# A change to a kernel

A Trainium2 kernel in Tile. Each change is traced through the code before it is run; then its result is given, and at the end why.

## The inputs

From the reference program:

~~~python
D_MODEL = 1024
BATCH = 1
SEQ = 2048
DEPTH = 1
CHUNK = 64
Q_BLOCK = 128
SB_HEADS = 16
SB_HEAD_DIM = 64
SB_WIDTH = SB_HEADS * SB_HEAD_DIM
CV_WIDTH = D_MODEL
CV_KERNEL = 31
LN_EPS = 1e-5
DEEPNORM_ALPHA = (2.0 * DEPTH) ** 0.25
DEEPNORM_BETA = (8.0 * DEPTH) ** -0.25
SPLIT_SIZES = (SB_WIDTH, SB_WIDTH, SB_WIDTH, SB_WIDTH, CV_WIDTH, CV_WIDTH, CV_WIDTH, D_MODEL, D_MODEL)
IN_WIDTH = sum(SPLIT_SIZES)
SPLIT_POINTS = tuple(int(i) for i in np.cumsum(SPLIT_SIZES)[:-1])
kernel_name = "stickbreak_conformer_gated_hybrid"
_first_inputs = setup_inputs
_narrow_inputs = setup_inputs
_drawn_inputs = setup_inputs
def setup_inputs(seed: int = 0) -> dict:
    key = jax.random.key(seed)
    ks = jax.random.split(key, 14)
    n = lambda kk, shape: jax.random.normal(kk, shape, dtype=jnp.float32)
    x = n(ks[0], (BATCH, SEQ, D_MODEL))
    ln_in_g = 1.0 + 0.02 * n(ks[1], (D_MODEL,))
    ln_in_b = 0.02 * n(ks[2], (D_MODEL,))
    w_in = n(ks[3], (DEPTH, D_MODEL, IN_WIDTH)) * D_MODEL ** -0.5
    w_sb_proj = n(ks[4], (DEPTH, SB_WIDTH, D_MODEL)) * (SB_WIDTH ** -0.5) * DEEPNORM_BETA
    conv_w = n(ks[5], (DEPTH, CV_KERNEL, CV_WIDTH)) * CV_KERNEL ** -0.5
    conv_b = 0.02 * n(ks[6], (DEPTH, CV_WIDTH))
    conv_ln_g = 1.0 + 0.02 * n(ks[7], (DEPTH, CV_WIDTH))
    conv_ln_b = 0.02 * n(ks[8], (DEPTH, CV_WIDTH))
    w_cv_proj = n(ks[9], (DEPTH, CV_WIDTH, D_MODEL)) * (CV_WIDTH ** -0.5) * DEEPNORM_BETA
    w_out = n(ks[10], (DEPTH, D_MODEL, D_MODEL)) * (D_MODEL ** -0.5) * DEEPNORM_BETA
    ln_post_g = 1.0 + 0.02 * n(ks[11], (DEPTH, D_MODEL))
    ln_post_b = 0.02 * n(ks[12], (DEPTH, D_MODEL))
    return {"x": x, "ln_in_g": ln_in_g, "ln_in_b": ln_in_b, "w_in": w_in,
            "w_sb_proj": w_sb_proj, "conv_w": conv_w, "conv_b": conv_b,
            "conv_ln_g": conv_ln_g, "conv_ln_b": conv_ln_b, "w_cv_proj": w_cv_proj,
            "w_out": w_out, "ln_post_g": ln_post_g, "ln_post_b": ln_post_b}
def setup_inputs(seed=0):
    import zlib
    import numpy as np
    out = dict(_first_inputs(seed))
    spreads = {}
    factors = {'ln_in_b': 2.759,
     'conv_b': 8.0,
     'conv_ln_g': 8.0,
     'conv_ln_b': 8.0,
     'ln_post_g': 2.829,
     'ln_post_b': 2.887}
    for name, (base, spread) in spreads.items():
        noise = np.random.default_rng([zlib.crc32(name.encode()), seed]).standard_normal(out[name].shape)
        drawn = base * np.exp(spread * noise) if base else spread * noise
        out[name] = __import__('jax').numpy.asarray(drawn.astype(out[name].dtype))
    for name, factor in factors.items():
        out[name] = (out[name] * factor).astype(out[name].dtype)
    return out
def setup_inputs(seed=0):
    out = dict(_narrow_inputs(seed))
    wider = {'conv_ln_g': 6.74, 'conv_ln_b': 7.01, 'ln_post_g': 3.18, 'ln_post_b': 3.18}
    for name, times in wider.items():
        mean = out[name].mean()
        out[name] = (mean + times * (out[name] - mean)).astype(out[name].dtype)
    return out
def setup_inputs(seed=0):
    import zlib
    import numpy as np
    out = dict(_drawn_inputs(seed))
    spreads = {}
    factors = {}
    for name, (base, spread) in spreads.items():
        noise = np.random.default_rng([zlib.crc32(name.encode()), seed]).standard_normal(out[name].shape)
        drawn = base * np.exp(spread * noise) if base else spread * noise
        out[name] = __import__('jax').numpy.asarray(drawn.astype(out[name].dtype))
    for name, factor in factors.items():
        out[name] = (out[name] * factor).astype(out[name].dtype)
    return out
~~~

## The kernel

This version passes the check below.

~~~python
from contextlib import ExitStack
import concourse.bass as bass
import concourse.tile as tile
from concourse import mybir
from concourse.masks import make_identity
from concourse._compat import with_exitstack
F32 = mybir.dt.float32
F32R = mybir.dt.float32r
AF = mybir.ActivationFunctionType
ALU = mybir.AluOpType
P = 128
S = 2048
D = 1024
KB = D // P
CH = 512
NCH = S // CH
HALF = 1024
NPAIR = 8
KW = 31
HALO = KW - 1
EPS = 1e-5
ALPHA = 2.0 ** 0.25
QS = 0.125
LOW = 10_000_000
COL_Q, COL_K, COL_V, COL_Z, COL_CV, COL_CG, COL_ZC, COL_GS, COL_GC = [i * D for i in range(9)]
@with_exitstack
def layer_kernel(ctx: ExitStack, tc, x, w_in, w_sb, w_cv, w_out, vecs, cw, rows, out):
    nc = tc.nc
    PS = bass.MemoryType.PSUM
    const = ctx.enter_context(tc.tile_pool(name="const", bufs=1))
    ident = const.tile([P, P], F32, name="ident")
    make_identity(nc, ident)
    ones = const.tile([P, P], F32, name="ones")
    nc.gpsimd.memset(ones, 1.0 / D)
    vec = const.tile([P, 5, KB], F32, name="vec")
    nc.sync.dma_start(out=vec, in_=vecs)
    g_in, b_in, c_b, c_g, c_lb = (vec[:, i, :] for i in range(5))
    cwt = const.tile([P, KB, KW], F32, name="cwt")
    nc.sync.dma_start(out=cwt, in_=cw)
    mhalf = const.tile([P, 1], F32, name="mhalf")
    nc.gpsimd.memset(mhalf, -0.5)
    mrs = const.tile([P, S // P, 2], F32, name="mrs")
    def dram(shape, dt, name):
        return tc.dram_tile(shape, dt, name=name)
    def spill(dst, src, eng=None):
        if src.dtype == F32R:
            src = src.bitcast(F32)
        if dst.dtype == F32R:
            dst = dst.bitcast(F32)
        (eng or nc.sync).dma_start(out=dst, in_=src)
    asb = {}
    acv = {}
    gat = {}
    mdr = {}
    for c in range(NCH):
        for m in range(KB):
            for e in ("h", "l"):
                asb[c, m, e] = dram([P, CH], F32R, f"asb{c}_{m}{e}")
                acv[c, m, e] = dram([P, CH], F32R, f"acv{c}_{m}{e}")
                mdr[c, m, e] = dram([P, CH], F32R, f"mdr{c}_{m}{e}")
            for e in ("s", "c", "z"):
                gat[c, m, e] = dram([P, CH], F32, f"gat{c}_{m}{e}")
    kdr = {(i, c, a): dram([P, CH], F32R, f"kdr{i}_{c}_{a}") for i in range(NPAIR) for c in (2, 3) for a in (0, 1)}
    vdr = {(i, c): dram([P, 4, 256], F32R, f"vdr{i}_{c}") for i in range(NPAIR) for c in (2, 3)}
    ydr = {(h, m): dram([P, HALF], F32, f"ydr{h}_{m}") for h in (0, 1) for m in range(KB)}
    ydr2 = {(h, m): dram([P, HALF], F32, f"ydq{h}_{m}") for h in (0, 1) for m in range(KB)}
    def load_w(pool, src, col):
        wv = src.rearrange("(kb p) n -> p kb n", p=P)
        hi = pool.tile([P, KB, P], F32R, name="whi", bufs=2)
        lo = pool.tile([P, KB, P], F32R, name="wlo", bufs=2)
        for g in range(2):
            ks = slice(g * 4, g * 4 + 4)
            raw = pool.tile([P, 4, P], F32, name="wraw", bufs=2)
            nc.sync.dma_start(out=raw, in_=wv[:, ks, col:col + P])
            nc.scalar.activation(hi[:, ks], raw, AF.Copy)
            nc.vector.tensor_tensor(out=lo[:, ks], in0=raw, in1=hi[:, ks].bitcast(F32), op=ALU.subtract)
        return hi, lo
    def mm3(ps, wh, wl, xh, xl):
        n = 0
        for kb in range(KB):
            for a, b in ((wh, xh), (wh, xl), (wl, xh)):
                nc.tensor.matmul(ps, lhsT=a[:, kb], rhs=b[:, kb], start=(n == 0), stop=(n == 3 * KB - 1))
                n += 1
    with ExitStack() as st:
        xa = st.enter_context(tc.tile_pool(name="xa", bufs=2))
        wp = st.enter_context(tc.tile_pool(name="wp", bufs=2))
        kv = st.enter_context(tc.tile_pool(name="kv", bufs=2))
        sg_p = st.enter_context(tc.tile_pool(name="sg", bufs=2))
        at = st.enter_context(tc.tile_pool(name="at", bufs=2))
        big_p = st.enter_context(tc.tile_pool(name="big", bufs=3))
        cs_p = st.enter_context(tc.tile_pool(name="cs", bufs=2))
        sm = st.enter_context(tc.tile_pool(name="sm", bufs=8))
        mm_p = st.enter_context(tc.tile_pool(name="mmp", bufs=2, space=PS))
        lg_p = st.enter_context(tc.tile_pool(name="lgp", bufs=2, space=PS))
        tp_p = st.enter_context(tc.tile_pool(name="tpp", bufs=3, space=PS))
        pv_p = st.enter_context(tc.tile_pool(name="pvp", bufs=1, space=PS))
        dd = at.tile([P, 642], F32, name="dd", bufs=1)
        nc.gpsimd.memset(dd, 0.0)
        nc.vector.tensor_copy(out=dd[:, 1:129], in_=ident)
        nbs = [at.tile([P, CH + 1], F32, name=f"nb{i}", bufs=1) for i in range(2)]
        for t in nbs:
            nc.gpsimd.memset(t[:, 0:1], 1.0)
        nbi = [0]
        halo = at.tile([P, KB, HALO], F32, name="halo", bufs=1)
        def big():
            return big_p.tile([P, HALF + 32], F32, name="big")
        def f5():
            return sg_p.tile([P, CH], F32, name="f5", bufs=3)
        def tpt():
            return tp_p.tile([P, CH], F32, name="tp")
        xt = {}
        def rsqrt_eps(dst, var, n):
            nc.gpsimd.tensor_scalar(out=dst, in0=var, scalar1=EPS, scalar2=None, op0=ALU.add)
            nc.gpsimd.tensor_tensor(out=dst, in0=dst, in1=mhalf.to_broadcast([P, n]), op=ALU.pow)
        def prep(c):
            xh = xa.tile([P, KB, CH], F32R, name="xh")
            xl = xa.tile([P, KB, CH], F32R, name="xl")
            xt[c] = (xh, xl)
            for hf in range(2):
                xs = []
                for j in (0, 1):
                    rb = c * 4 + hf * 2 + j
                    xr = big()[:, :D]
                    nc.sync.dma_start(out=xr, in_=x[rb * P:(rb + 1) * P, :])
                    bs = sm.tile([P, 2, 6], F32, name="bs")
                    for q in range(2):
                        nc.vector.bn_stats(out=bs[:, q], in_=xr[:, q * CH:(q + 1) * CH])
                    nc.vector.bn_aggr(out=mrs[:, rb], in_=bs)
                    rsqrt_eps(mrs[:, rb, 1:2], mrs[:, rb, 1:2], 1)
                    nc.vector.tensor_scalar(out=xr, in0=xr, scalar1=mrs[:, rb, 0:1], scalar2=mrs[:, rb, 1:2],
                                            op0=ALU.subtract, op1=ALU.mult)
                    xs.append(xr)
                for kp in range(KB // 2):
                    tp = tpt()
                    f = f5()
                    for q in range(2):
                        kb = kp * 2 + q
                        for j in range(2):
                            nc.tensor.transpose(out=tp[:, (q * 2 + j) * P:(q * 2 + j + 1) * P],
                                                in_=xs[j][:, kb * P:(kb + 1) * P], identity=ident)
                    for q in range(2):
                        kb = kp * 2 + q
                        nc.scalar.activation(f[:, q * 256:q * 256 + 256], tp[:, q * 256:q * 256 + 256], AF.Identity,
                                             scale=g_in[:, kb:kb + 1], bias=b_in[:, kb:kb + 1])
                    fv = f.rearrange("p (q r) -> p q r", q=2)
                    hs = slice(hf * 256, hf * 256 + 256)
                    ks = slice(kp * 2, kp * 2 + 2)
                    nc.scalar.activation(xh[:, ks, hs], fv, AF.Copy)
                    nc.vector.tensor_tensor(out=xl[:, ks, hs], in0=fv, in1=xh[:, ks, hs].bitcast(F32), op=ALU.subtract)
        def proj(col, h, use):
            wh, wl = load_w(wp, w_in, col)
            for c in (2 * h + 1, 2 * h):
                ps = mm_p.tile([P, CH], F32, name="mm")
                mm3(ps, wh, wl, *xt[c])
                use(c, ps)
        qd, ql, k2, v2, sz = {}, {}, {}, {}, {}
        def split(ps, hi, lo):
            nc.scalar.activation(hi, ps, AF.Copy)
            nc.vector.tensor_tensor(out=lo, in0=ps, in1=hi.bitcast(F32), op=ALU.subtract)
        def use_q(i):
            def use(c, ps):
                hi = sg_p.tile([P, CH], F32R, name="sh", bufs=2)
                lo = kv.tile([P, CH], F32R, name="ql", bufs=3)
                split(ps, hi, lo)
                ql[i, c] = lo
                for a in range(2):
                    t = kv.tile([P, CH], F32R, name="qd", bufs=5)
                    qd[i, c, a] = t
                    for b in range(2):
                        spill(t[b * 64:b * 64 + 64], hi[a * 64:a * 64 + 64])
            return use
        def use_k(i):
            def use(c, ps):
                hi = sg_p.tile([P, CH], F32R, name="sh", bufs=2)
                lo = sg_p.tile([P, CH], F32R, name="sl", bufs=2)
                split(ps, hi, lo)
                for a in range(2):
                    t = kv.tile([P, CH], F32R, name="k2", bufs=8)
                    k2[i, c, a] = t
                    spill(t[a * 64:a * 64 + 64], hi[a * 64:a * 64 + 64])
                    spill(t[64 - a * 64:128 - a * 64], lo[a * 64:a * 64 + 64])
                    if c >= 2:
                        spill(kdr[i, c, a], t)
            return use
        def use_v(i):
            def use(c, ps):
                s = f5()
                nc.scalar.activation(s, ps, AF.Copy)
                tp = tpt()
                for j in range(4):
                    nc.tensor.transpose(out=tp[:, j * P:(j + 1) * P], in_=s[:, j * P:(j + 1) * P], identity=ident)
                t = kv.tile([P, 4, 256], F32R, name="v2", bufs=4)
                tv = t.rearrange("p b (x d) -> p b x d", d=64)
                pv = tp.rearrange("p (b x d) -> p b x d", b=4, d=64)
                nc.scalar.activation(tv[:, :, 0::3, :], pv, AF.Copy)
                nc.vector.tensor_tensor(out=tv[:, :, 1:3, :], in0=pv, in1=tv[:, :, 0::3, :].bitcast(F32), op=ALU.subtract)
                v2[i, c] = t
                if c >= 2:
                    spill(vdr[i, c], t)
            return use
        def silu(ps, dst):
            s = f5()
            nc.scalar.activation(s, ps, AF.Sigmoid)
            nc.vector.tensor_tensor(out=dst, in0=ps, in1=s, op=ALU.mult)
        def use_z(i):
            def use(c, ps):
                t = sg_p.tile([P, CH], F32, name="sz", bufs=2)
                silu(ps, t)
                sz[i, c] = t
            return use
        def reload_kv(i):
            for c in (2, 3):
                for a in range(2):
                    t = kv.tile([P, CH], F32R, name="k2", bufs=8)
                    spill(t, kdr[i, c, a])
                    k2[i, c, a] = t
                t = kv.tile([P, 4, 256], F32R, name="v2", bufs=4)
                spill(t, vdr[i, c])
                v2[i, c] = t
        og = {}
        def attn_steps(i, c, a):
            carry = [None] * 4
            po = []
            hs = slice(a * 64, a * 64 + 64)
            ls = slice(64 - a * 64, 128 - a * 64)
            def step(kc):
                def go():
                    diag = kc == c
                    ws = []
                    kt = k2[i, kc, a]
                    for j in range(4):
                        off = j * P if diag else 0
                        w = CH - off
                        lg = lg_p.tile([P, CH], F32, name="lg")
                        js = slice(j * P, (j + 1) * P)
                        nc.tensor.matmul(lg[:, :w], lhsT=qd[i, c, a][:, js], rhs=kt[:, off:], start=True, stop=False)
                        nc.tensor.matmul(lg[:, :w], lhsT=ql[i, c][hs, js], rhs=kt[hs, off:], start=False, stop=True)
                        nb = nbs[nbi[0]]
                        nbi[0] ^= 1
                        be = at.tile([P, CH], F32, name="be", bufs=2)
                        nc.scalar.activation(nb[:, 1:w + 1], lg[:, :w], AF.Sigmoid, scale=-QS)
                        nc.scalar.activation(be[:, :w], lg[:, :w], AF.Sigmoid, scale=QS)
                        wt = at.tile([P, CH + 1], F32, name="wt", bufs=5)
                        last = kc == NCH - 1
                        n = w if last else w + 1
                        nc.vector.tensor_tensor_scan(
                            out=wt[:, :n], data0=nb[:, :n], data1=dd[:, :n] if diag else dd[:, 129:129 + n],
                            initial=0.0 if diag else carry[j], op0=ALU.mult, op1=ALU.add)
                        if not last:
                            cy = sm.tile([P, 1], F32, name="cy")
                            nc.gpsimd.tensor_copy(out=cy, in_=wt[:, w:w + 1])
                            carry[j] = cy
                        nc.vector.tensor_tensor(out=wt[:, :w], in0=wt[:, :w], in1=be[:, :w], op=ALU.mult)
                        ws.append((wt, off))
                    if diag:
                        po.append(pv_p.tile([P, CH], F32, name="pv"))
                    for sb in (3, 2, 1, 0):
                        nj = sb + 1 if diag else 4
                        n = nj * P
                        tp = tpt()
                        for j in range(nj):
                            wt, off = ws[j]
                            nc.tensor.transpose(out=tp[:, j * P:(j + 1) * P],
                                                in_=wt[:, sb * P - off:(sb + 1) * P - off], identity=ident)
                        th = at.tile([P, CH], F32R, name="th", bufs=2)
                        tl = at.tile([P, CH], F32R, name="tl", bufs=2)
                        split(tp[:, :n], th[:, :n], tl[:, :n])
                        lv = v2[i, kc][:, sb, a * P:(a + 1) * P]
                        nc.tensor.matmul(po[0][:, :n], lhsT=lv, rhs=th[:, :n], start=(diag and sb == 3), stop=False)
                        nc.tensor.matmul(po[0][:, :n], lhsT=lv, rhs=tl[:, :n], start=False,
                                         stop=(kc == NCH - 1 and sb == 0))
                    if kc == NCH - 1:
                        o = f5()
                        if a == 0:
                            og[i, c] = sg_p.tile([P, CH], F32, name="og", bufs=2)
                        nc.scalar.activation(o[hs], po[0][ls], AF.Copy)
                        nc.vector.tensor_tensor(out=og[i, c][hs], in0=po[0][hs], in1=o[hs], op=ALU.add)
                return go
            return [step(kc) for kc in range(c, NCH)]
        def finish(i, c):
            def go():
                g = og[i, c]
                nc.vector.tensor_tensor(out=g, in0=g, in1=sz[i, c], op=ALU.mult)
                hi = sg_p.tile([P, CH], F32R, name="sh", bufs=2)
                lo = sg_p.tile([P, CH], F32R, name="sl", bufs=2)
                split(g, hi, lo)
                spill(asb[c, i, "h"], hi)
                spill(asb[c, i, "l"], lo)
            return go
        ub = {}
        def conv_u(m, h):
            def go_g():
                u = big()
                ub[h, m] = u
                if h == 1:
                    nc.gpsimd.memset(u[:, HALF:HALF + HALO], 0.0)
                else:
                    nc.gpsimd.tensor_copy(out=u[:, HALF:HALF + HALO], in_=halo[:, m])
                def use(c, ps):
                    nc.scalar.activation(u[:, (c - 2 * h) * CH:(c - 2 * h + 1) * CH], ps, AF.Sigmoid)
                proj(COL_CG + m * P, h, use)
            def go_v():
                u = ub[h, m]
                def use(c, ps):
                    us = u[:, (c - 2 * h) * CH:(c - 2 * h + 1) * CH]
                    nc.vector.tensor_tensor(out=us, in0=ps, in1=us, op=ALU.mult)
                proj(COL_CV + m * P, h, use)
                if h == 1:
                    nc.gpsimd.tensor_copy(out=halo[:, m], in_=u[:, :HALO])
                with tc.high_priority(offset=-LOW):
                    conv(m, h)
            return [go_g, go_v]
        acc = {}
        def conv(m, h):
            u = ub[h, m]
            y = big()[:, :HALF]
            nc.vector.tensor_scalar(out=y, in0=u[:, 0:HALF], scalar1=cwt[:, m, KW - 1:KW], scalar2=c_b[:, m:m + 1],
                                    op0=ALU.mult, op1=ALU.add)
            for d in range(1, KW):
                k = KW - 1 - d
                nc.vector.scalar_tensor_tensor(out=y, in0=u[:, d:d + HALF], scalar=cwt[:, m, k:k + 1], in1=y,
                                               op0=ALU.mult, op1=ALU.add)
            nc.sync.dma_start(out=ydr[h, m], in_=y)
            if m == 0:
                acc[h] = cs_p.tile([P, HALF], F32, name="cs")
                nc.gpsimd.tensor_copy(out=acc[h], in_=y)
            else:
                nc.gpsimd.tensor_tensor(out=acc[h], in0=acc[h], in1=y, op=ALU.add)
        def chan_mean(src, dst):
            for q in range(2):
                ps = tpt()
                nc.tensor.matmul(ps, lhsT=ones, rhs=src[:, q * CH:(q + 1) * CH], start=True, stop=True)
                nc.scalar.activation(dst[:, q * CH:(q + 1) * CH], ps, AF.Copy)
        def conv_ln(h):
            mu = cs_p.tile([P, HALF], F32, name="cs")
            chan_mean(acc[h], mu)
            sq = cs_p.tile([P, HALF], F32, name="cs")
            for m in range(KB):
                y = big()[:, :HALF]
                nc.sync.dma_start(out=y, in_=ydr[h, m])
                nc.vector.tensor_tensor(out=y, in0=y, in1=mu, op=ALU.subtract)
                nc.sync.dma_start(out=ydr2[h, m], in_=y)
                y2 = big()[:, :HALF]
                nc.scalar.activation(y2, y, AF.Square)
                if m == 0:
                    nc.gpsimd.tensor_copy(out=sq, in_=y2)
                else:
                    nc.gpsimd.tensor_tensor(out=sq, in0=sq, in1=y2, op=ALU.add)
            rs = cs_p.tile([P, HALF], F32, name="cs")
            vps = tpt()
            nb = HALF // P
            for b in range(nb):
                nc.tensor.matmul(vps[:, b:b + 1], lhsT=sq[:, b * P:(b + 1) * P], rhs=ones[:, 0:1], start=True, stop=True)
            vr = sm.tile([P, nb], F32, name="vr", bufs=1)
            nc.vector.tensor_copy(out=vr, in_=vps[:, :nb])
            rsqrt_eps(vr, vr, nb)
            for q in range(2):
                ps = tpt()
                for b in range(4):
                    n = q * 4 + b
                    rb = sm.tile([P, P], F32, name="rb", bufs=1)
                    nc.vector.tensor_copy(out=rb, in_=vr[:, n:n + 1].to_broadcast([P, P]))
                    nc.tensor.matmul(ps[:, b * P:(b + 1) * P], lhsT=rb, rhs=ident, start=True, stop=True)
                nc.scalar.activation(rs[:, q * CH:(q + 1) * CH], ps, AF.Copy)
            for m in range(KB):
                y = big()[:, :HALF]
                nc.sync.dma_start(out=y, in_=ydr2[h, m])
                nc.vector.tensor_tensor(out=y, in0=y, in1=rs, op=ALU.mult)
                s = big()[:, :HALF]
                nc.scalar.activation(s, y, AF.Sigmoid, scale=c_g[:, m:m + 1], bias=c_lb[:, m:m + 1])
                nc.scalar.activation(y, y, AF.Identity, scale=c_g[:, m:m + 1], bias=c_lb[:, m:m + 1])
                nc.vector.tensor_tensor(out=y, in0=y, in1=s, op=ALU.mult)
                for q in range(2):
                    c = 2 * h + q
                    nc.sync.dma_start(out=s[:, q * CH:(q + 1) * CH], in_=gat[c, m, "z"])
                nc.vector.tensor_tensor(out=y, in0=y, in1=s, op=ALU.mult)
                for q in range(2):
                    c = 2 * h + q
                    hi = sg_p.tile([P, CH], F32R, name="sh", bufs=2)
                    lo = sg_p.tile([P, CH], F32R, name="sl", bufs=2)
                    split(y[:, q * CH:(q + 1) * CH], hi, lo)
                    spill(acv[c, m, "h"], hi)
                    spill(acv[c, m, "l"], lo)
        def gate(m, h, col, e):
            def go():
                def use(c, ps):
                    s = f5()
                    if e == "z":
                        z = f5()
                        nc.scalar.activation(z, ps, AF.Sigmoid)
                        nc.vector.tensor_tensor(out=s, in0=ps, in1=z, op=ALU.mult)
                    else:
                        nc.scalar.activation(s, ps, AF.Sigmoid)
                    nc.sync.dma_start(out=gat[c, m, e], in_=s)
                proj(col + m * P, h, use)
            return go
        def qkv(i, h):
            def f(col, use):
                return lambda: proj(col + i * P, h, use(i))
            r = [f(COL_K, use_k), f(COL_Q, use_q), f(COL_V, use_v)]
            if h == 0:
                r.append(lambda: reload_kv(i))
            return r
        def merge(main, fill):
            nf = 0
            for n, s in enumerate(main):
                s()
                want = (n + 1) * len(fill) // len(main)
                while nf < want:
                    fill[nf]()
                    nf += 1
        for h in (1, 0):
            for c in (2 * h + 1, 2 * h):
                prep(c)
            for f in qkv(0, h):
                f()
            for i in range(NPAIR):
                main = []
                for a in range(2):
                    for c in (2 * h + 1, 2 * h):
                        main += attn_steps(i, c, a)
                fill = [lambda i=i: proj(COL_Z + i * P, h, use_z(i))]
                if i + 1 < NPAIR:
                    fill += qkv(i + 1, h)
                fill += conv_u(i, h)
                fill += [gate(i, h, COL_ZC, "z"), gate(i, h, COL_GS, "s"), gate(i, h, COL_GC, "c")]
                merge(main, fill)
                for c in (2 * h + 1, 2 * h):
                    finish(i, c)()
            with tc.high_priority(offset=-LOW):
                conv_ln(h)
    with ExitStack() as st:
        ap_ = st.enter_context(tc.tile_pool(name="ap", bufs=2))
        wp = st.enter_context(tc.tile_pool(name="wp2", bufs=2))
        gp = st.enter_context(tc.tile_pool(name="gp", bufs=4))
        mm_p = st.enter_context(tc.tile_pool(name="mm2", bufs=6, space=PS))
        for c in (3, 2, 1, 0):
            acts = {}
            for n, src in (("c", acv), ("s", asb)):
                for e in ("h", "l"):
                    t = ap_.tile([P, KB, CH], F32R, name=f"a{n}{e}")
                    for m in range(KB):
                        spill(t[:, m], src[c, m, e])
                    acts[n, e] = t
            for m in range(KB):
                parts = []
                for n, wsrc in (("c", w_cv), ("s", w_sb)):
                    wh, wl = load_w(wp, wsrc, m * P)
                    g = gp.tile([P, CH], F32, name="g")
                    nc.sync.dma_start(out=g, in_=gat[c, m, n])
                    ps = mm_p.tile([P, CH], F32, name="mm")
                    mm3(ps, wh, wl, acts[n, "h"], acts[n, "l"])
                    nc.vector.tensor_tensor(out=g, in0=ps, in1=g, op=ALU.mult)
                    parts.append(g)
                a, b = parts
                nc.vector.tensor_tensor(out=a, in0=a, in1=b, op=ALU.add)
                hi = gp.tile([P, CH], F32R, name="hi", bufs=2)
                lo = gp.tile([P, CH], F32R, name="lo", bufs=2)
                nc.scalar.activation(hi, a, AF.Copy)
                nc.vector.tensor_tensor(out=lo, in0=a, in1=hi.bitcast(F32), op=ALU.subtract)
                spill(mdr[c, m, "h"], hi)
                spill(mdr[c, m, "l"], lo)
    with ExitStack() as st:
        wp = st.enter_context(tc.tile_pool(name="wp3", bufs=1))
        mp = st.enter_context(tc.tile_pool(name="mp", bufs=2))
        zp = st.enter_context(tc.tile_pool(name="zp", bufs=3))
        sm = st.enter_context(tc.tile_pool(name="sm3", bufs=8))
        mm_p = st.enter_context(tc.tile_pool(name="mm3", bufs=3, space=PS))
        bc = wp.tile([P, 4, D], F32, name="bc")
        nc.sync.dma_start(out=bc, in_=rows.unsqueeze(0).to_broadcast([P, 4, D]))
        for q in range(2):
            nc.scalar.activation(bc[:, q], bc[:, q], AF.Copy, scale=ALPHA)
        woh = wp.tile([P, KB, D], F32R, name="woh")
        wol = wp.tile([P, KB, D], F32R, name="wol")
        for kb in range(KB):
            raw = zp.tile([P, D], F32, name="raw", bufs=2)
            nc.sync.dma_start(out=raw, in_=w_out[kb * P:(kb + 1) * P, :])
            nc.scalar.activation(woh[:, kb], raw, AF.Copy)
            nc.vector.tensor_tensor(out=wol[:, kb], in0=raw, in1=woh[:, kb].bitcast(F32), op=ALU.subtract)
        for c in (3, 2, 1, 0):
            mh = mp.tile([P, KB, CH], F32R, name="mh")
            ml = mp.tile([P, KB, CH], F32R, name="ml")
            for m in range(KB):
                spill(mh[:, m], mdr[c, m, "h"])
                spill(ml[:, m], mdr[c, m, "l"])
            for j in range(4):
                rb = c * 4 + j
                z = zp.tile([P, D], F32, name="z")
                nc.sync.dma_start(out=z, in_=x[rb * P:(rb + 1) * P, :])
                nc.vector.tensor_scalar(out=z, in0=z, scalar1=mrs[:, rb, 0:1], scalar2=mrs[:, rb, 1:2],
                                        op0=ALU.subtract, op1=ALU.mult)
                nc.vector.tensor_tensor(out=z, in0=z, in1=bc[:, 0], op=ALU.mult)
                nc.vector.tensor_tensor(out=z, in0=z, in1=bc[:, 1], op=ALU.add)
                ps = mm_p.tile([P, 2, CH], F32, name="o")
                js = slice(j * P, (j + 1) * P)
                for q in range(2):
                    n = 0
                    for kb in range(KB):
                        for a, b in ((mh, woh), (mh, wol), (ml, woh)):
                            nc.tensor.matmul(ps[:, q], lhsT=a[:, kb, js], rhs=b[:, kb, q * CH:(q + 1) * CH],
                                             start=(n == 0), stop=(n == 3 * KB - 1))
                            n += 1
                bs = sm.tile([P, 2, 6], F32, name="bs")
                for q in range(2):
                    zs = z[:, q * CH:(q + 1) * CH]
                    nc.vector.tensor_tensor(out=zs, in0=ps[:, q], in1=zs, op=ALU.add)
                    nc.vector.bn_stats(out=bs[:, q], in_=zs)
                mv = sm.tile([P, 2], F32, name="mv")
                nc.vector.bn_aggr(out=mv, in_=bs)
                nc.gpsimd.tensor_scalar(out=mv[:, 1:2], in0=mv[:, 1:2], scalar1=EPS, scalar2=None, op0=ALU.add)
                nc.gpsimd.tensor_tensor(out=mv[:, 1:2], in0=mv[:, 1:2], in1=mhalf, op=ALU.pow)
                nc.vector.tensor_scalar(out=z, in0=z, scalar1=mv[:, 0:1], scalar2=mv[:, 1:2],
                                        op0=ALU.subtract, op1=ALU.mult)
                nc.vector.tensor_tensor(out=z, in0=z, in1=bc[:, 2], op=ALU.mult)
                nc.vector.tensor_tensor(out=z, in0=z, in1=bc[:, 3], op=ALU.add)
                nc.sync.dma_start(out=out[rb * P:(rb + 1) * P, :], in_=z)
def kernel(**inputs):
    import numpy as np
    import concourse.bacc as bacc
    from concourse.bass_utils import run_bass_kernel_spmd
    def chan(v):
        return v.reshape(KB, P).T
    a = {n: np.asarray(v) for n, v in inputs.items()}
    ins = {
        "x": a["x"][0, ::-1],
        "w_in": a["w_in"][0],
        "w_sb": a["w_sb_proj"][0],
        "w_cv": a["w_cv_proj"][0],
        "w_out": a["w_out"][0],
        "vecs": np.stack([chan(a["ln_in_g"]), chan(a["ln_in_b"]), chan(a["conv_b"][0]), chan(a["conv_ln_g"][0]),
                          chan(a["conv_ln_b"][0])], axis=1),
        "cw": a["conv_w"][0].T.reshape(KB, P, KW).transpose(1, 0, 2),
        "rows": np.stack([a["ln_in_g"], a["ln_in_b"], a["ln_post_g"][0], a["ln_post_b"][0]]),
    }
    ins = {n: np.ascontiguousarray(v) for n, v in ins.items()}
    nc = bacc.Bacc("TRN2", target_bir_lowering=False, num_devices=1)
    args = [nc.dram_tensor(f"in_{n}", v.shape, mybir.dt.from_np(v.dtype), kind="ExternalInput").ap() for n, v in ins.items()]
    args.append(nc.dram_tensor("out_0", (S, D), F32, kind="ExternalOutput").ap())
    with tile.TileContext(nc) as tc:
        layer_kernel(tc, *args)
    r = run_bass_kernel_spmd(nc, [{f"in_{n}": v for n, v in ins.items()}], core_ids=[0])
    return np.ascontiguousarray(r.results[0]["out_0"][::-1])[None]
~~~

## The check

Each version is built for the chip and then run in the instruction-level simulator with its race detector on. The run must end, and the outputs must be finite and agree with the reference within bounds. A version can fail by a data race, a semaphore race, a deadlock, NaN or inf, wrong values, a read of memory that it has not written, or a refusal by the build. The simulator fills memory that was never written with NaN and refuses most reads of bytes that still belong to an earlier tile. Tile gives a tile its slot at its first write; tiles of one tag take their slots in the order in which the code first writes them, while other ready work may be reordered; a deadlock over slots is found when the kernel is built.

## Change 1, to the kernel above

~~~diff
--- before.py
+++ after.py
@@ -90,9 +90,9 @@
         big_p = st.enter_context(tc.tile_pool(name="big", bufs=3))
         cs_p = st.enter_context(tc.tile_pool(name="cs", bufs=2))
         sm = st.enter_context(tc.tile_pool(name="sm", bufs=8))
-        mm_p = st.enter_context(tc.tile_pool(name="mmp", bufs=2, space=PS))
+        mm_p = st.enter_context(tc.tile_pool(name="mmp", bufs=3, space=PS))
         lg_p = st.enter_context(tc.tile_pool(name="lgp", bufs=2, space=PS))
-        tp_p = st.enter_context(tc.tile_pool(name="tpp", bufs=3, space=PS))
+        tp_p = st.enter_context(tc.tile_pool(name="tpp", bufs=2, space=PS))
         pv_p = st.enter_context(tc.tile_pool(name="pvp", bufs=1, space=PS))
         dd = at.tile([P, 642], F32, name="dd", bufs=1)
         nc.gpsimd.memset(dd, 0.0)
~~~

### Trace

1. The diff has one hunk with two altered lines. `mm_p` ("mmp", PSUM, one tag "mm") goes from 2 slots to 3. `tp_p` ("tpp", PSUM, one tag "tp") goes from 3 slots to 2. No shape, index, semaphore or SBUF pool is touched.

2. PSUM space. Each tile in the four pools is `[P, CH]` F32, 512 x 4 = 2048 bytes, one bank. Before: mm 2 + lg 2 + tp 3 + pv 1 = 8. After: 3 + 2 + 2 + 1 = 8. The PSUM page gives 8 banks per partition, so the total fits exactly. The later pools "mm2" (6 banks) and "mm3" (3 x 2 banks) open after the first `ExitStack` closes and are unchanged.

3. Does any code hold three "tp" tiles at once? The users of `tpt()` are taken one by one.
`prep`: `tp = tpt()`, four transposes, two activations into `f`, then the next `kp`. One tile is live, and its release needs only `f`, an SBUF tile.
`use_v`: one `tp`, four transposes of `s`, read by the activation and the subtract into `t`. One live.
`step`: per `sb`, one `tp`, transposes, then `split(tp[:, :n], th, tl)`. One live per `sb`.
`chan_mean`: one `ps` per q, read by one activation.
`conv_ln`: `vps = tpt()` is read by `tensor_copy(out=vr, in_=vps[:, :nb])` before the q loop, whose `ps` is one per q.
No body needs a second tile in order to release its first.

4. Slot-cycle question: tiles of a tag are first written in code order, yet `conv` and `conv_ln` carry a low priority. Can a "tp" of `conv_ln(1)` block those of the h = 0 pass? The h = 1 `conv_ln` has 2 + 1 + 2 = 5 "tp" tiles, which stand in the order before `prep(1)` for h = 0. Thus `prep(1)` waits for `conv_ln(1)` to fill them; this order does not depend on the slot count. What `conv_ln(1)` waits on is `acc[1]`, `ydr` and "big"/"cs" slots, all fed by h = 1 work earlier in code. With two slots, the first write of tile n waits for the release of one of the tiles before it, all earlier in code. Each such wait points backward.

5. A backward wait closes a cycle only if the release of an earlier tile depends on a later first write. `vps` is released by the copy into `vr` (tag "vr", bufs=1); in h = 0 `vr` waits for the h = 1 `rb` copies, which lie earlier. `rb` bufs=1: each copy waits for the previous matmul into the same `ps`; `ps` of q = 0 stays live across four `rb` tiles, none of which needs a "tp". In `step`, `split` needs "th"/"tl" slots, released by the `po[0]` matmuls, which wait on `v2` and `po[0]`. `po[0]` is a pv tile of one slot, first written at sb = 3 of the diagonal step and released by `o` and `og` at kc = 3. Its holder's remaining steps lie before the next diagonal step in `main`. `use_v` can be interleaved between by `merge`, but its tp is released into a "v2" slot.

6. Does that "v2" slot wait forward? "v2" has 4 slots. In h = 1, pair i uses c = 3, 2 and pair i + 1 the other two: 4 live. In h = 0 pair i uses c = 1, 0 plus reloaded 3, 2, so all four are live while `fill` runs `qkv(i + 1, 0)`. The tile for pair i + 1, c = 1 waits for pair i's c = 1 tile, whose last reader is the final c = 0 step, a = 1. That reader comes after `use_v` in code. The "tp" of `use_v` is written by transposes and stays held until `tv` gets its slot.

7. That is the forward dependency. Count held tiles: `proj` for V calls `use(1, ps)` then `use(0, ps)`. Pair i's v2 in order: c = 1, c = 0, then reloads c = 2, 3. In h = 0, `main` has a = 0: c = 1 (kc 1,2,3), c = 0 (kc 0..3), then a = 1 likewise: 14 steps. `fill` has 1 + 4 + 2 + 3 = 10 entries (9 are for h = 1 apart from reload). V is fill index 3, run when (n + 1) * 10 // 14 reaches 4, at n = 5, after six steps. Eight steps remain, each needing four "tp" tiles.
The two V tiles hold two "tp" slots: the first waits for v2 c = 1, read by kc = 1 at n = 11, the second for c = 0, read at n = 10. With three slots one stayed free for the steps n = 6 to 11; with two, none does.

8. Could the second V tile avoid holding a slot? Its first write needs only `s` from `f5()` (3 slots) and an "mm" tile. It precedes step 6's "tp" in tag order, so step 6's first transpose must wait for a release of one of these two. Both releases need steps 10 and 11. The cycle stands whatever the priority.

9. The third "mm" slot adds only slack. Orders of PSUM access are tracked by Tile, so no race follows. The cycle is met at scheduling, in pair 0 of h = 0, since `qkv(1, 0)` is in its fill. Forecast: a deadlock over "tp" slots against "v2" slots, found when the kernel is built.

Verdict before the run: it deadlocks (chance of passing: 6 in 100).

### Result

The version deadlocked.

~~~text
DeadlockException: Deadlock detected!
Tile ql_11586 (needed by I-11588, InstTensorTensor from kernel.py::159) is waiting for a slot of tag 'ql' (without tag= or offset=, a tile's tag is its name) of pool 'kv' (bufs=3); all of that tag's slots are held by ql_10805, ql_10840, ql_11551.
Tile v2_11725 (needed by I-11726, InstActivation from kernel.py::195) is waiting for a slot of tag 'v2' (without tag= or offset=, a tile's tag is its name) of pool 'kv' (bufs=4); all of that tag's slots are held by v2_10891, v2_10926, v2_10933, v2_10939.
Tile tp_11799 (needed by I-11800, InstMatmult from kernel.py::263) is waiting for a slot of tag 'tp' (without tag= or offset=, a tile's tag is its name) of pool 'tpp' (bufs=2); all of that tag's slots are held by tp_11720, tp_11755.
Tile qd_11592 (needed by I-11593, InstDMACopy from kernel.py::50) is waiting for a slot of tag 'qd' (without tag= or offset=, a tile's tag is its name) of pool 'kv' (bufs=5); all of that tag's slots are held by qd_10811, qd_10846, qd_11554, qd_11557, qd_11589.
Tile k2_11847 (needed by I-11848, InstDMACopy from kernel.py::50) is waiting for a slot of tag 'k2' (without tag= or offset=, a tile's tag is its name) of pool 'kv' (bufs=8); all of that tag's slots are held by k2_10731, k2_10766, k2_10931, k2_10937, k2_11303, k2_11306, k2_11338, k2_11341.
Tile wt_11876 (needed by I-11877, InstTensorScalarPtr from kernel.py::246) is waiting for a slot of tag 'wt' (without tag= or offset=, a tile's tag is its name) of pool 'at' (bufs=5); all of that tag's slots are held by wt_11769, wt_11778, wt_11787, wt_11796, wt_11865.
Tile lg_11953 (needed by I-11954, InstMatmult from kernel.py::236) is waiting for a slot of tag 'lg' (without tag= or offset=, a tile's tag is its name) of pool 'lgp' (bufs=2); all of that tag's slots are held by lg_11892, lg_11942.
[cut]
~~~

## Trying a fix

Steps 7 and 8 found it: tp_11720 and tp_11755 are the V transposes, tp_11799 (line 263) is step 6's, and v2_11725 (line 195) lacks a slot. The repair must emit V behind the last readers at n = 10 and 11, keeping both pool sizes.

~~~diff
--- before.py
+++ after.py
@@ -421,8 +421,9 @@
                         main += attn_steps(i, c, a)
                 fill = [lambda i=i: proj(COL_Z + i * P, h, use_z(i))]
-                if i + 1 < NPAIR:
-                    fill += qkv(i + 1, h)
+                nxt = qkv(i + 1, h) if i + 1 < NPAIR else []
+                fill += nxt[:2]
                 fill += conv_u(i, h)
                 fill += [gate(i, h, COL_ZC, "z"), gate(i, h, COL_GS, "s"), gate(i, h, COL_GC, "c")]
+                fill += nxt[2:]
                 merge(main, fill)
                 for c in (2 * h + 1, 2 * h):
~~~

V becomes fill index 8 of 10, emitted after n = 12, because 13 * 10 // 14 is 9 while 12 * 10 // 14 is 8. Its "v2" waits then point backward. The reload keeps its place behind V. The risk is the gates moved ahead: the second Q tile can hold one "mm" slot until n = 9, but two of three remain for them, and their "f5" tiles drain to DRAM. No space total changes. Chance of passing: 88 in 100.

The patched version passed the check.

The run confirms that the deadlock is gone with both pool sizes kept; it was not run on a chip. The patch cures the fault, and gives up overlap: in the h = 0 half only step n = 13 follows V in code, against eight before. "The repair must emit V behind the last readers" is too strong: another "v2" slot, given SBUF room, could also let V's "tp" go earlier. The move of all three gates and `conv_u` ahead of V was tested only together with V's.

## Why change 1 failed

The deciding rule, given with the check, is that first writes of one tag keep code order: a later step's transpose cannot overtake V's two "tp" tiles. Before the change a third "tp" slot stayed free while those two waited, so the same `use_v` lines passed: the steps ran on through it until step n = 10 freed a "v2" slot.

On a chip. The build stops while the instructions are being ordered, so no program exists and nothing reaches a chip.

The trace in hindsight. Right, by the right cause; step 7 decided it, and its n = 5, 14 steps, 10 fills and n = 10, 11 recount correctly.

Step 5 is false in "each copy waits for the previous matmul into the same `ps`" for the first `rb` copy of q = 1, which waits for a matmul into the `ps` of q = 0. That wait also points backward.

Step 6 is false in "whose last reader is the final c = 0 step, a = 1": that step is kc = 3 at n = 13; the c = 1 tile is last read at kc = 1, n = 11, as step 7 says.

Step 7 is false in "the first waits for v2 c = 1" and "the second for c = 0", and step 6 in "waits for pair i's c = 1 tile": the message has the first waiting on any of four slots, and c = 0 frees first, at n = 10; the second then gets the slot of c = 1, at n = 11.

The message bears out step 9's choice of pair 0: the holders `ql_10805` and `k2_10766` lie 39 ids apart, `ql_11551` and `k2_11341` 210, so the older holders came from the uninterleaved `qkv(0, h)`. The patched version passed with both pool sizes as changed, which fits a fault of order between V and the steps that free "v2".

To carry over. When a tag loses slots, count how many of its tiles can sit waiting for another tag that is full, and check that a slot remains for the steps later in code whose reads free that other tag, or that those steps come first in code.
